# A change to a kernel

A Trainium2 kernel in raw Bass. Each change is traced through the code before it is run; then its result is given, and at the end why.

## The inputs

From the reference program:

~~~python
D_MODEL = 1024
BATCH = 1
SEQ = 256
DEPTH = 2
N_A = DEPTH // 2
N_B = DEPTH - N_A
HEAD_DIM = 64
MIX_WIDTH = D_MODEL
MEM_HEADS = 4
MEM_WIDTH = MEM_HEADS * HEAD_DIM
MEM_LEN = 256
CONV_CH = MIX_WIDTH - MEM_WIDTH
CONV_K = 3
NSA_HEADS = CONV_CH // HEAD_DIM
NSA_KV_GROUPS = 2
NSA_HPG = NSA_HEADS // NSA_KV_GROUPS
N_BRANCH = 3
NSA_Q_WIDTH = NSA_HEADS * HEAD_DIM
NSA_GATE_WIDTH = NSA_HEADS * N_BRANCH
CMP_LEN = 32
CMP_STRIDE = 16
CMP_HIDDEN = 256
SEL_BLOCK = 64
SEL_TOPK = 16
N_LOCAL_SEL = 2
WINDOW = 512
Q_BLOCK = 128
REL_BUCKETS = 32
REL_MAX_DIST = 1024
FF_DIM = 4 * D_MODEL
EPS = 1e-6
NEG = -1e30
FORCE_SCORE = 1e4
DEPTH_2 = 1
CHUNK = 64
NORM_EPS = 1e-6
RWKV_HEAD = 64
RWKV_WIDTH = D_MODEL
RWKV_HEADS = RWKV_WIDTH // RWKV_HEAD
DECAY_LORA = 64
AAA_LORA = 64
GATE_LORA = 128
RWKV_GN_EPS = 64e-5
RWKV_SPLITS = (RWKV_WIDTH, 2 * RWKV_WIDTH, 3 * RWKV_WIDTH, 3 * RWKV_WIDTH + DECAY_LORA, 3 * RWKV_WIDTH + DECAY_LORA + AAA_LORA)
SSD_WIDTH = 2 * D_MODEL
def setup_inputs(seed=0):
    out = dict(first_inputs(seed))
    for name, value in second_inputs(seed + 1).items():
        if name != "x":
            out[name + "_2"] = value
    return out
def setup_inputs(seed=0):
    import zlib
    import numpy as np
    out = dict(_drawn_inputs(seed))
    spreads = {}
    factors = {'b_q_gain': 5.214,
     'k_gain': 3.906,
     'mem_norm': 4.303,
     'mem_q_gain': 8.0,
     'mem_k_gain': 4.683,
     'b_gate_2': 3.558,
     'rwkv_w_decay_2': 4.713,
     'rwkv_k_k_2': 8.729,
     'rwkv_ln_g_2': 5.847,
     'rwkv_ln_b_2': 8.0,
     'ssd_norm_g_2': 3.428,
     'b_router_group_2': 38.469,
     'b_router_expert_2': 42.945,
     'cmp_pos': 2.811,
     'rwkv_r_k_2': 4.353,
     'ffn_norm_g_2': 4.361}
    for name, (base, spread) in spreads.items():
        noise = np.random.default_rng([zlib.crc32(name.encode()), seed]).standard_normal(out[name].shape)
        drawn = base * np.exp(spread * noise) if base else spread * noise
        out[name] = jnp.asarray(drawn.astype(out[name].dtype))
    for name, factor in factors.items():
        out[name] = (out[name] * factor).astype(out[name].dtype)
    return out
~~~

## The kernel

This version passes the check below. Parts that the changes do not touch are left out, as marked.

~~~python
from contextlib import ExitStack, contextmanager
import numpy as np
import concourse.bass as bass
from concourse import mybir
F32 = mybir.dt.float32
F32R = mybir.dt.float32r
BF16 = mybir.dt.bfloat16
I32 = mybir.dt.int32
ALU = mybir.AluOpType
ACT = mybir.ActivationFunctionType
AX = mybir.AxisListType
P = 128
S = 256
# ... lines 14 to 16 left out
HD = 64
# ... lines 18 to 29 left out
NC = S // CMP_S - 1
# ... lines 31 to 38 left out
SW = 2048
SH = SW // HD
SG = 4
# ... lines 42 to 46 left out
RING = 4
SLOTS = 64
FAR = 1024.0
UC = 512
# ... lines 51 to 114 left out
        _, kc, cols = self.src[n]
# ... lines 116 to 121 left out
        before = [u for u in range(n - RING, -1, -RING) if self.src[u] is not None][:1]
        assert not before or before[0] < end
        if before and before[0] in self.done:
# ... lines 125 to 127 left out
    def prefetch(self, sp, end, ahead=0):
# ... lines 129 to 132 left out
def program(nc, a, out, at, dumps=()):
    with ExitStack() as ctx:
# ... lines 135 to 157 left out
        ps = ctx.enter_context(nc.psum_tensor("ps", [P, 8, 512], F32))
# ... lines 159 to 163 left out
        def c_(name):
            lo, hi = at[name]
            return const[:, lo:hi]
        ident = c_("ident")
# ... lines 168 to 173 left out
                    def _(sp):
                        sp.dma_start(dd, t[tuple(slice(None) for _ in t.shape)]).then_inc(ds, 16)
                        sp.wait_ge(ds, 16)
# ... lines 177 to 188 left out
        def mlp_units(layer):
            v = []
            for j in range(FF // UC):
                v.append(kxn(a["w_up"][layer], 0, D, j * UC, UC))
                v.append(kxn(a["w_down"][layer], j * UC, UC, 0, D))
# ... lines 194 to 221 left out
        for e in range(NE):
# ... lines 223 to 228 stand in the diff
            loaded = sem(name + "_loaded")
            n_banks = 8
            bank = lambda j: ps[:, j % n_banks]
            nth = [sum(on_vector(i) == on_vector(j) for i in range(j + 1)) for j in range(n_jobs)]
            with meeting() as block:
                @block.tensor
                def _(pe):
                    for j in range(n_jobs):
                        if j >= n_banks:
                            b = j - n_banks
                            pe.wait_ge(free_v if on_vector(b) else free_a, nth[b])
                        produce(pe, j, bank(j)).then_inc(full, 1)
                    for u, j in dict(uses).items():
                        stream.done[u] = (full, j + 1)
                @block.vector
                def _(dve):
                    chain = Chain(dve, chain_v)
                    for j in range(n_jobs):
                        if on_vector(j):
                            dve.wait_ge(full, j + 1)
                            consume(dve, j, bank(j), chain, True).then_inc(free_v, 1)
                @block.scalar
                def _(act):
                    chain = Chain(act, chain_a)
                    for j in range(n_jobs):
                        if not on_vector(j):
                            act.wait_ge(full, j + 1)
                            consume(act, j, bank(j), chain, False).then_inc(free_a, 1)
                @block.sync
                def _(sp):
                    for dst, src in loads:
                        sp.dma_start(dst, src).then_inc(loaded, 16)
                    if uses:
                        stream.prefetch(sp, max(dict(uses)) + 1, ahead)
# ... lines 263 to 269 stand in the diff
            followed, next_hi = sem(name + "_followed"), sem(name + "_next_hi")
            half_chunks = KD // 2
            n_banks = 8
            bank = lambda j: ps[:, j % n_banks]
            nth = lambda j: sum(on_vector(i) == on_vector(j) for i in range(j + 1))
# ... lines 275 to 277 left out
            n_full = n_used = 0
            for _, _, products in units:
# ... lines 280 to 283 left out
                n_full += len(done)
                n_used += not done
                whole[1].append((full, n_full) if done else (used, n_used))
            with ExitStack() as on:
# ... lines 288 to 302 left out
                def programme(split_w, split_h, empty, later=None, split_next=None):
# ... lines 304 to 311 left out
                    for n in range(len(units)):
# ... lines 313 to 315 left out
                        if early and n == len(units) - 1:
# ... lines 317 to 325 left out
                with meeting() as block:
                    if on_pool:
                        @block.gpsimd
                        def _(pool):
# ... lines 330 to 335 stand in the diff
                                for step, (job, kind, c0, width, t, first, last) in \
                                        [(s, p) for s in steps(2 * n + half) for p in products]:
# ... lines 338 to 342 left out
                                    if half == 0 and first and job >= n_banks:
                                        b = job - n_banks
                                        pe.wait_ge(free_v if on_vector(b) else free_a, nth(b))
# ... lines 346 to 357 left out
                                    if last and half == 1:
# ... lines 359 to 364 stand in the diff
                        def split_w(n, s):
# ... lines 366 to 374 left out
                        def empty(j):
                            if not on_vector(j):
                                act.wait_ge(full, j + 1)
                                consume(act, j, bank(j), chain, False).then_inc(free_a, 1)
                            if act_then:
                                act.wait_ge(free_v, nth(j))
                                act_then(act, j).then_inc(followed, 1)
                        def split_next():
                            w, raw, u = early
# ... lines 384 to 388 left out
                    def _(dve):
# ... lines 390 to 400 left out
                        def empty(j):
                            if on_vector(j):
                                dve.wait_ge(full, j + 1)
                                consume(dve, j, bank(j), chain, True).then_inc(free_v, 1)
                        def later(j):
                            dve.wait_ge(followed, j + 1)
                            dve_then(dve, j, chain)
                        def split_next():
                            w, raw, u = early
# ... lines 410 to 412 left out
                        programme(split_w, split_h, empty, later if dve_then else None, split_next)
                    @block.sync
                    def _(sp):
                        for dst, source in loads:
                            sp.dma_start(dst, source).then_inc(loaded, 16)
                        for n, (u, _, _) in enumerate(units):
                            stream.done[u] = (w_lo, 2 * (n + 1) + 2)
                        stream.prefetch(sp, units[-1][0] + 1, ahead)
                        if loads:
                            sp.wait_ge(loaded, 16 * len(loads))
# ... lines 423 to 474 left out
        for name, _, n in gain_rows:
# ... lines 476 to 479 left out
        def gain(name, i=0, n=HD):
            lo = g_at[name][0] + i
            return gains[:, lo:lo + n]
# ... lines 483 to 491 left out
        def opening(mem, rows, table, hb, kn, kv, sq, st):
# ... lines 493 to 506 left out
            on_pool = [r for r in row_list if r[0]]
            x_banks = [4, 5, 6, 7, 0, 1, 2, 3]
            keys = lambda l: kv[:, l, :, 0:MW]
            with meeting() as block:
# ... lines 511 to 642 left out
                def _(pe):
# ... lines 644 to 665 left out
                    pe.wait_ge(rows_landed, 16 * len(on_pool))
# ... lines 667 to 669 left out
                    pe.matmul(ps[0:NH, 6, :], table[0:NBK + 1, :], c_("hot")[0:NBK + 1, :],
# ... lines 671 to 691 left out
        def norm(name, src, outs, scaled=None, sync=None):
            with ExitStack() as on:
# ... lines 694 to 701 left out
                with meeting() as block:
# ... lines 703 to 718 left out
                    def _(dve):
# ... lines 720 to 726 left out
                        for c in range(KD):
# ... lines 728 to 731 left out
                            for n, (gname, g0, (hi, lo)) in enumerate(in_parts):
                                dve.wait_ge(led, c * len(in_parts) + n + 1)
                                dve.scalar_tensor_tensor(lo[:, c, :], ps[:, c, 0:S], col(gname, g0 + c),
# ... lines 735 to 740 stand in the diff
                            pe.transpose(ps[:, c, 0:P], scaled[:, 0, c * P:(c + 1) * P], ident)
                        pe.wait_ge(scaled_a, 1)
                        for c in range(KD):
                            pe.transpose(ps[:, c, P:S], scaled[:, 1, c * P:(c + 1) * P], ident).then_inc(turned, 1)
                    @block.gpsimd
                    def _(pool):
                        pool.wait_ge(squares, NT)
                        pool.tensor_scalar(stat[:, 0, :], stat[:, 0, :], EPS, None, ALU.add).then_inc(squares, 1)
                        pool.wait_ge(squares, NT + 1)
                        pool.tensor_tensor(stat[:, 1, :], stat[:, 0, :], c_("minus_half")[:, 0:NT], ALU.pow)\
                            .then_inc(rooted, 1)
                    @block.sync
# ... lines 753 to 761 stand in the diff
                        act.activation(sq, src, ACT.Square, scale=HD ** -0.5 / k).then_inc(sums, 1)
                    for n, (dst, src, sq, st, g, k) in enumerate(items):
                        act.wait_ge(means, 2 * n + 2)
                        act.activation(st[:, 1], st[:, 0], ACT.Sqrt).then_inc(roots, 1)
                @block.vector
                def _(dve):
                    for n, (dst, src, sq, st, g, k) in enumerate(items):
# ... lines 769 to 772 left out
                    for dst, src in copies:
                        dve.tensor_copy(dst, src)
                    at = 0
                    for n, (dst, src, sq, st, g, k) in enumerate(items):
# ... lines 777 to 788 left out
        def attention(name, items, cat, cT=None):
            n = len(items)
# ... lines 791 to 794 left out
            for i, it in enumerate(items):
# ... lines 796 to 798 left out
            small = any(it["kind"] == "c" for it in items)
            deep = 3
            with ExitStack() as on:
# ... lines 802 to 815 left out
                def segments(buf, i):
                    it = items[i]
                    return buf[:, i % deep, 0:2 * it["per"]]
                def packed(i):
                    it = items[i]
                    return probs[:, i % deep, 0:2 * it["per"] * it["keys"]]
                with meeting() as block:
                    @block.tensor
                    def _(pe):
                        def scores(i):
                            it = items[i]
                            if i >= 2:
                                if items[i - 2]["kind"] == "mem":
# ... lines 829 to 834 left out
                        def turn(i):
                            it = items[i]
# ... lines 837 to 847 left out
                        def values(i):
                            it = items[i]
# ... lines 850 to 856 left out
                                p_t = cT[:, it["t"], b * P:(b + 1) * P] if where == "c" else pT[:, i % 2, b * P:(b + 1) * P]
                                mm = pe.matmul(dst, v, p_t, start=begin, stop=end)
# ... lines 859 to 867 stand in the diff
                                values(i - 1)
                    @block.vector
                    def _(dve):
                        chain = Chain(dve, chain_sem)
                        def maxima(i):
                            it = items[i]
# ... lines 874 to 904 left out
                        def scale(i):
                            it = items[i]
# ... lines 907 to 922 left out
                        def take(i):
                            it = items[i]
# ... lines 925 to 941 left out
                    def _(act):
                        def exps(i):
                            it = items[i]
# ... lines 945 to 988 left out
        def add_projection(name, u0, src, early=None):
# ... lines 990 to 1010 left out
                def _(pe):
                    for c in range(chunks):
                        if c >= 8:
                            pe.wait_ge(left, c - 7)
                        for t in range(NT):
                            mm = pe.transpose(ps[:, c % 8, t * P:(t + 1) * P], src[:, t, c * P:(c + 1) * P], ident)
                        mm.then_inc(turned, 1)
                @block.scalar
                def _(act):
                    for c in range(chunks):
                        act.wait_ge(turned, c + 1)
                        act.activation(pair[0][:, c, :], ps[:, c % 8, 0:S], ACT.Copy, scale=scale(c) if scale else 1.0)\
                            .then_inc(led, 1)
                @block.vector
                def _(dve):
                    for c in range(chunks):
                        dve.wait_ge(led, c + 1)
                        dve.scalar_tensor_tensor(pair[1][:, c, :], ps[:, c % 8, 0:S], scale(c) if scale else 1.0,
                                                 pair[0][:, c, :].bitcast(F32), ALU.mult, ALU.subtract)\
                            .then_inc(left, 1)
        def close_sums(pe, closed=None):
            nought = c_("noughts").bitcast(BF16)
# ... lines 1033 to 1037 left out
        def mlp(layer, h_both, w_first):
# ... lines 1039 to 1047 left out
            ups, rest, rect, squared, hid_hi, hid_lo, downs, closed, w_hi, w_lo = \
                (sem(f"mlp{layer}_{s}") for s in ("ups", "rest", "summed", "squared", "hid_hi", "hid_lo", "downs",
# ... lines 1050 to 1052 left out
            with ExitStack() as on:
# ... lines 1054 to 1068 left out
                with meeting() as block:
                    @block.tensor
                    def _(pe):
                        nought = c_("noughts").bitcast(BF16)
# ... lines 1073 to 1107 left out
                    def _(act):
# ... lines 1109 to 1131 left out
                        act.activation(begun[:, 0:1], c_("noughts")[0:1, 0:1], ACT.Copy).then_inc(w_hi, 2)
# ... lines 1133 to 1140 left out
                    def _(dve):
# ... lines 1142 to 1161 left out
                        dve.tensor_copy(begun[:, 1:2], c_("noughts")[0:1, 0:1]).then_inc(w_lo, 2)
# ... lines 1163 to 1175 left out
                    def _(sp):
                        stream.prefetch(sp, u0)
                        with sp.Fori(0, trips - 1) as i:
                            for n in range(RING):
                                sp.wait_ge(w_lo, i * (body * pieces) + 2 * (n + 1))
                                sp.dma_start(stream.view(u0 + n), (up_v, down_v)[n % 2][i + 1, n // 2])\
                                    .then_inc(stream.sems[n], 16)
                        for n in range(RING):
                            stream.done[u0 + n_units - RING + n] = (w_lo, (trips - 1) * body * pieces + 2 * (n + 1))
                        stream.issued = u0 + n_units
                        stream.prefetch(sp, u0 + n_units)
        def conv_layer(kn, first):
            with ExitStack() as on:
# ... lines 1189 to 1213 left out
                def query_norm(dve, t, chain):
# ... lines 1215 to 1218 left out
                    g = gain("mem_q_gain").unsqueeze(1).broadcast_to(shape)
# ... lines 1220 to 1232 left out
                def query_roots(pool, taken, nth):
                    for t in range(NT):
                        pool.wait_ge(taken, nth(q_job + t))
                        pool.tensor_scalar(st[:, 0, t], st[:, 0, t], 1.0, EPS * HD, ALU.mult, ALU.add)\
                            .then_inc(q_added, 1)
                        pool.wait_ge(q_added, t + 1)
# ... lines 1239 to 1245 stand in the diff
                        src = (qn[:, t], kn[:, 1, t])[of]
# ... lines 1247 to 1252 left out
                early = mlp_first(0, first)
                add_projection("out0", unit["out0"], cat, early)
                return early[0]
        def memory_queries(layer, q, qT):
            with ExitStack() as on:
                qn = sb("mq_n", [P, NT, MW], on=on)
# ... lines 1259 to 1265 stand in the diff
            return dict(
                kind="mem", t=t, per=2, keys=M, factors=[], taker="scalar",
                scores=[(a_, k * M, M, qT[rows(a_), k, t * P:(t + 1) * P], mem_kT[rows(a_), layer, k, :])
                        for k in range(2) for a_ in range(2)],
                values=[(chunk0 + k, a_, mem_v[:, layer, kt, (2 * k + a_) * HD:(2 * k + a_ + 1) * HD],
# ... lines 1271 to 1278 left out
        def shared_kv(sh, hkv):
            with ExitStack() as on2:
# ... lines 1281 to 1303 left out
                    return copy(eng, vector, kv[:, t, second * 2 * P:(second + 1) * 2 * P], bank[:, 0:2 * P])
                stage("kv", 2 + 2 * NT, produce, consume, on_vector=lambda j: j < 2 or j % 2 == 0,
# ... lines 1306 to 1311 stand in the diff
                            for g in range(G):
                                for part in range(2):
                                    src = pair[:, i, g, part * CMP_S:part * CMP_S + NC * CMP_S]\
                                        .rearrange("p (c l two) -> p l c two", c=NC, two=2)[:, :, :, 0]
                                    pos = col("cmp_pos", i * CMP_L // 2 + part * half, half)
                                    dve.tensor_tensor(flat[:, i, part * half:(part + 1) * half, g * NC:(g + 1) * NC],
                                                      src, pos.unsqueeze(2).broadcast_to([P, half, NC]), ALU.add)
# ... lines 1319 to 1326 left out
                stage("cmp1", 2, mlp1, lambda eng, j, bank, chain, vector:
                      eng.activation(hidden[:, j, :], bank[0:G * NC, 0:CMP_H], ACT.Gelu_apprx_tanh),
                      on_vector=lambda j: False, uses={u1: 0, u1 + 1: 1})
# ... lines 1330 to 1355 left out
                stage("cmp2", 2, mlp2, take2, on_vector=lambda j: True)
                sq = sb("kn_sq", [P, 3, NT, G, HD], on=on2)
                st = sb("kn_st", [P, 3, 2, NT, G], on=on2)
                items = [([cdup[:, :, w].unsqueeze(1) for w in range(2)], kc[:, :, :, :], sq[0:NC, 2, 0:1],
                          st[0:NC, 2, :, 0:1], gain("k_gain", 0)[0:NC, :], 1.0)]
                for b in range(2):
                    src = heads(kv[:, :, 2 * b * P:(2 * b + 1) * P])
                    items.append(([dup[:, b, :, :, w] for w in range(2)], src, sq[:, b], st[:, b],
                                  gain("k_gain", (1 + b) * HD), 1.0))
                head_norm("kn", items, copies=[(sh["v"][b][:, :, :], kv[:, :, (2 * n + 1) * P:(2 * n + 2) * P])
# ... lines 1366 to 1384 left out
        def nsa_layer(sh, first):
            with ExitStack() as on:
# ... lines 1387 to 1426 left out
                items = []
# ... lines 1428 to 1466 left out
                early = mlp_first(1, first)
                add_projection("out1", unit["out1"], cat, early)
                return early[0]
        def rwkv(by_a):
            with ExitStack() as on:
# ... lines 1472 to 1477 left out
                with ExitStack() as on2:
# ... lines 1479 to 1488 left out
                    split_stage("rwkv_in", feature_products(u0, n_ch), consume, hT, on_vector=lambda j: True,
# ... lines 1490 to 1508 left out
                with meeting() as block:
                    @block.tensor
                    def _(pe):
                        for n in range(CH):
                            for c in range(RC):
                                for hp in range(2):
                                    mm = pe.matmul(ps[rows(hp), n, c * CT:(c + 1) * CT], y_of[rows(hp), n, c, :],
                                                   c_("ident64")[rows(hp), :], start=True, stop=True)
                            mm.then_inc(turned, 1)
                    @block.scalar
                    def _(act):
                        for n in range(CH):
                            act.wait_ge(turned, n + 1)
                            act.activation(pair[0][:, :, n * CT:(n + 1) * CT],
                                           ps[:, n].rearrange("p (c s) -> p c s", c=RC), ACT.Copy).then_inc(led, 1)
                    @block.vector
                    def _(dve):
                        for n in range(CH):
                            dve.wait_ge(led, n + 1)
                            part = slice(n * CT, (n + 1) * CT)
                            dve.tensor_tensor(pair[1][:, :, part], ps[:, n].rearrange("p (c s) -> p c s", c=RC),
                                              pair[0][:, :, part].bitcast(F32), ALU.subtract)
                project("up_rwkv", unit["up_rwkv"], None, by_a, pair=pair)
        def rwkv_prepare(on, lora, r, k, v, w_da, w_g, qr, bh, kh, kk, carry, bonus, gate):
# ... lines 1533 to 1548 left out
            ident64 = c_("ident64")
# ... lines 1550 to 1553 left out
            wide = lambda v, n: v.unsqueeze(2).broadcast_to([P, n, S])
            chunks = lambda z, h: part(z, h).rearrange("p c (n s) -> p (c n) s", n=CH)
# ... lines 1556 to 1569 stand in the diff
                            mm = pe.matmul(ps[:, 4, t * RH + 2 * c:t * RH + 2 * c + 2], tmp[:, c, t * P:(t + 1) * P],
                                           c_("headsel"), start=True, stop=True)
                    mm.then_inc(lengths, 1)
                    pe.wait_ge(up_out, 2 * RC)
                    for n in range(CH):
                        for c in range(RC):
                            for hp in range(2):
# ... lines 1577 to 1582 stand in the diff
                            for t in range(NT):
                                lo = (c % 2) * S + t * P
# ... lines 1585 to 1637 left out
                def _(dve):
# ... lines 1639 to 1642 left out
                    for c in range(RC):
                        dve.wait_ge(up_out, 2 * c + 1)
                        last = dve.tensor_tensor_scan(sums[:, c * CH:(c + 1) * CH, :].rearrange("p n s -> p (n s)"),
                                                      c_("restart"), dec[:, c, :], 0.0, ALU.mult, ALU.add)
# ... lines 1647 to 1681 left out
                def _(pool):
                    chain = Chain(pool, chain_p)
                    chain(pool.tensor_scalar(keep[:, :], col("k_a", 0, RC), -1.0, 1.0, ALU.mult, ALU.add))
                    for c in range(RC):
                        pool.wait_ge(up_out, 2 * c + 2)
                        last = pool.tensor_scalar(kh[:, c, :], aa[:, c, :], col("k_a", c), keep[:, c:c + 1],
                                                  ALU.mult, ALU.add)
                    last.then_inc(khat, 1)
        def rwkv_chunks(on, v, r, k, gate, bonus, qr, bh, kh, kk, carry):
# ... lines 1691 to 1792 left out
                def _(pe):
                    for n, (g, p, s) in enumerate(order):
                        if s >= 0:
                            pe.wait_ge(taken, n - 1)
                            products(pe, g, p, s).then_inc(made, 1)
# ... lines 1798 to 1856 left out
            with meeting() as block:
                @block.tensor
                def _(pe):
                    for n in range(CH):
                        for s in range(3):
                            for p in range(2):
                                if s == 2:
                                    pe.wait_ge(seq_taken, at_step[(n, 1, p)])
                                if (n, s, p) in at_step:
                                    if before(n, s, p):
                                        pe.wait_ge(seq_taken, before(n, s, p))
                                    sequence(pe, n, s, p).then_inc(seq_made, 1)
                        for p in range(2):
# ... lines 1870 to 1875 stand in the diff
                    wide = lambda z: z.unsqueeze(2).broadcast_to([P, RC, HD])
                    def step(n, s, p):
# ... lines 1878 to 1933 left out
        def ssd(keep):
            HG = SH // SG
            GW = SW // SG
            with ExitStack() as on:
# ... lines 1938 to 1941 left out
                with ExitStack() as on2:
                    dts = sb("ssd_dt", [SH, 6, S], on=on2)
                    xT = sb("ssd_xT", [P, SW // P, S], on=on2)
                    nx, nb = SW // P, 2 * SG
                    n_raw = 3
                    raws = sb("ssd_raw", [P, n_raw, S], on=on2)
                    part = lambda j: xT[:, j, :] if j < nx else bc[:, j - nx, :]
                    chunk_bank = lambda j: ps[:, (j // 2) % 6, (j % 2) * S:(j % 2 + 1) * S]
                    full, raw_out, tapped, tap_chain, opened, x_turned, xs_out = \
                        (sem("xbc_" + s) for s in ("full", "raw_out", "tapped", "tap_chain", "opened", "x_turned", "xs_out"))
# ... lines 1952 to 1962 left out
                    with meeting() as block:
                        @block.tensor
                        def _(pe):
# ... lines 1966 to 1980 left out
                            def turn_x(i4):
                                pe.wait_ge(opened, 4 * i4 + 4)
                                for t in range(NT):
                                    if i4:
                                        pe.wait_ge(xs_out, 2 * i4 + t - 1)
# ... lines 1986 to 1991 left out
                            for n in range(6):
                                unit_products(n)
                                if 1 <= n <= nx // 4:
                                    turn_x(n - 1)
                            pe.wait_ge(dt_made, 1)
                            pe.wait_ge(xs_out, nx // 2 - 1)
                            for i, src in enumerate((z_, u_)):
                                for t in range(NT):
# ... lines 2000 to 2005 stand in the diff
                                if n < 2:
# ... lines 2007 to 2016 left out
                            def first_tap(j):
# ... lines 2018 to 2020 left out
                                act.activation(part(j), chunk_bank(j), ACT.Identity, bias=col("ssd_conv_b", j),
                                               scale=col("ssd_conv_w", 3 * (nx + nb) + j))
# ... lines 2023 to 2027 left out
                            def take_x(i4):
                                for t in range(NT):
                                    act.wait_ge(x_turned, 2 * i4 + t + 1)
                                    act.activation(xs[:, t, i4 * 512:(i4 + 1) * 512], ps[:, 6 + t], ACT.Copy)\
                                        .then_inc(xs_out, 1)
# ... lines 2033 to 2039 left out
                            for n in range(6):
# ... lines 2041 to 2047 left out
                                if 2 <= n <= nx // 4 + 1:
# ... lines 2049 to 2055 left out
                        def _(dve):
# ... lines 2057 to 2070 left out
                            def other_taps(j):
                                dve.wait_ge(raw_out, j + 1)
                                d = part(j)
                                for tap in (2, 1, 0):
                                    back = 3 - tap
                                    last = dve.scalar_tensor_tensor(d[:, back:], raws[:, j % n_raw, 0:S - back],
                                                                    col("ssd_conv_w", tap * (nx + nb) + j), d[:, back:],
# ... lines 2078 to 2113 left out
                        def _(sp):
                            stream.done[ud] = (dt_full, 1)
                            for n in range(6):
                                stream.done[u0 + n] = (w_lo, 2 * (n + 1) + 1)
                            stream.prefetch(sp, u0 + 3)
                            sp.wait_ge(dt_made, 1)
                            sp.dma_start(acs_row, u_).then_inc(row_out, 16)
                            stream.prefetch(sp, u0 + 6)
                            sp.wait_ge(row_out, 16)
# ... lines 2123 to 2145 left out
                incl = c_("strict_incl")[:, P:]
                per_head = lambda z: z.rearrange("p (h d) -> p h d", d=HD)
                wide = lambda z: z.unsqueeze(2).broadcast_to([P, HG, HD])
                with meeting() as block:
                    @block.sync
                    def _(sp):
                        for q in range(2 * SG):
                            if q >= 2:
                                sp.wait_ge(segs, (q - 1) * HH)
                            sp.dma_start(acs[:, q % 2, :, :], bass.AP(acs_row.tensor, q * HH * S, [[0, P], [1, HH * S]])
                                         .rearrange("p (h s) -> p h s", h=HH)).then_inc((rows_in, rows_in2)[q % 2], 16)
                        for g in range(SG):
                            stream.done[uz + g] = (z_made, NT * (g + 1))
                        stream.prefetch(sp, uz + SG)
                    @block.tensor
                    def _(pe):
# ... lines 2162 to 2172 left out
                        for g in range(SG):
# ... lines 2174 to 2179 stand in the diff
                            if g >= 2:
# ... lines 2181 to 2248 left out
                    def _(pool):
                        for g in range(SG):
                            pool.wait_ge(means, g + 1)
                            pool.tensor_tensor(st[:, 1, g], st[:, 0, g], c_("minus_half")[:, 0:NT], ALU.pow)\
                                .then_inc(roots, 1)
                    @block.vector
                    def _(dve):
# ... lines 2256 to 2272 left out
                        def weigh(h):
# ... lines 2274 to 2286 left out
                        def skipped(g):
                            for t in range(NT):
                                chain(dve.tensor_tensor(per_head(xd[:, t, :]), per_head(xs[:, t, g * GW:(g + 1) * GW]),
                                                        wide(gain("d_skip", g * HG, HG)), ALU.mult))
# ... lines 2291 to 2315 left out
                        for h in range(SH):
# ... lines 2317 to 2321 left out
                            weigh(h)
# ... lines 2323 to 2348 left out
        def merge(by_a, by_b, bias, gates):
            with ExitStack() as on:
# ... lines 2351 to 2353 left out
                def weigh(dve, j, chain):
# ... lines 2355 to 2359 left out
                        dve.tensor_tensor(part(by_a), part(by_a), src, ALU.add)
                split_stage("gate", token_products(ug, 4), lambda eng, j, bank, chain, vector:
# ... lines 2362 to 2368 stand in the diff
                add_projection("out2", unit["out2"], mT)
        NR = NG + NE
# ... lines 2371 to 2380 left out
        def router(flag, scaled, h_tok, rank, wr, gate_parts, eye, rows, stored):
            with ExitStack() as on:
# ... lines 2383 to 2405 left out
                before = c_("strict_incl")[:, 0:P]
                with meeting() as block:
                    @block.tensor
                    def _(pe):
# ... lines 2410 to 2412 left out
                        nought = c_("noughts").bitcast(BF16)
                        for b in range(4, 8):
                            pe.matmul(ps[:, b], nought[:, 0:P], nought[:, 0:UC], start=True, stop=False)
                        pe.wait_ge(feature_out, 1)
# ... lines 2417 to 2422 stand in the diff
                        pe.matmul(ps[:, 2, NE:2 * NE], before, flat(mask, 1), start=False, stop=True)\
# ... lines 2424 to 2429 left out
                        pe.matmul(ps[0:1, 0, S:S + 1], c_("ones")[:, 0:1], late_any[:, :], start=True,
# ... lines 2431 to 2445 left out
                    def _(dve):
# ... lines 2447 to 2464 left out
                        first_max(gsel[:, :, :], gl, s1[:, 0, :], c_("desc4"), shape4, None, s1[:, 1, :])
# ... lines 2466 to 2479 left out
                        first_max(one[:, 0], pr[:, :, :], s1[:, 0, :], c_("desc8"), shape8, None, s1[:, 1, :])
                        chain(dve.tensor_scalar(t8[:, :, :], one[:, 0], -2.0, None, ALU.mult))
                        chain(dve.tensor_tensor(left[:, :, :], pr[:, :, :], t8[:, :, :], ALU.add))
                        first_max(one[:, 1], left[:, :, :], s1[:, 2, :], c_("desc8"), shape8, None, s1[:, 1, :])
# ... lines 2484 to 2528 left out
                    def _(sp):
                        sp.wait_ge(taken, 1)
                        sp.dma_start(gate_row, rows[:, :]).then_inc(stored, 16)
# ... lines 2532 to 2540 left out
        def experts_stage(h_tok, rank_col, more, landed_more, gate_parts, eye, rows_stored, final_row, final_landed):
# ... lines 2542 to 2547 left out
            with ExitStack() as on:
# ... lines 2549 to 2579 left out
                with meeting() as block:
# ... lines 2581 to 2641 left out
                    def _(act):
# ... lines 2643 to 2650 left out
                        act.activation(y_hi[:, :], c_("noughts"), ACT.Copy).then_inc(y_out, 1)
# ... lines 2652 to 2657 left out
                    def _(dve):
# ... lines 2659 to 2692 left out
                        dve.tensor_copy(y_lo[:, :], c_("noughts")).then_inc(y_rest, 1)
                        dve.tensor_copy(spread[:, 1, :], c_("noughts")[:, 0:S]).then_inc(spread_ready, 1)
# ... lines 2695 to 2707 left out
                    def _(sp):
                        stream.prefetch(sp, u0)
                        sp.dma_start(final_row[:, :], everywhere(a["final_norm_g_2"], D)).then_inc(final_landed, 16)
                        sp.wait_ge(rows_stored, 16)
                        for n in range(n_slots, 3 * NE):
                            e, kind = divmod(n - n_slots, 3)
                            sp.wait_ge(lowered if kind == 2 else grown, e + 1)
                            sp.dma_start(slot(n), stream.src[u0 + n][0]).then_inc(landed(n), 16)
# ... lines 2716 to 2771 left out
                    def _(act):
                        with act.If(any_late(act)):
                            with act.Fori(0, trips) as i:
                                for b in range(body):
                                    for m in range(nb):
                                        act.wait_ge(grown, i * (body * 2 * nb) + (b * 2 * nb + m + 1))
                                        act.activation(both(act_, m), ps[:, m], ACT.Silu).then_inc(opened, 1)
# ... lines 2779 to 2824 left out
        def final_norm(row, landed):
            with ExitStack() as on:
# ... lines 2827 to 2831 left out
                with meeting() as block:
                    @block.sync
                    def _(sp):
                        for t in range(NT):
                            sp.wait_ge(done, t + 1)
                            sp.dma_start(out[0, t * P:(t + 1) * P, :], y[:, t, :]).then_inc(stored, 16)
                        sp.wait_ge(stored, 16 * NT)
                    @block.scalar
                    def _(act):
                        act.activation(sq[:, 0, :], x[:, 0, :], ACT.Square, scale=D ** -0.5, accum_out=st[:, 0, 0:1])\
                            .then_inc(sums, 1)
                    @block.vector
                    def _(dve):
                        dve.scalar_tensor_tensor(sq[:, 1, :], x[:, 1, :], 1.0 / D, x[:, 1, :], ALU.mult, ALU.mult,
                                                 accum_out=st[:, 0, 1:2]).then_inc(sums, 1)
                        dve.wait_ge(rooted, 1)
                        dve.wait_ge(landed, 16)
                        for t in range(NT):
                            dve.scalar_tensor_tensor(y[:, t, :], x[:, t, :], st[:, 1, t:t + 1], row[:, :],
                                                     ALU.mult, ALU.mult).then_inc(done, 1)
                    @block.gpsimd
                    def _(pool):
                        pool.wait_ge(sums, NT)
                        pool.tensor_scalar(st[:, 0, :], st[:, 0, :], EPS, None, ALU.add).then_inc(sums, 1)
                        pool.wait_ge(sums, NT + 1)
                        pool.tensor_tensor(st[:, 1, :], st[:, 0, :], c_("minus_half")[:, 0:NT], ALU.pow).then_inc(rooted, 1)
# ... lines 2858 to 2862 left out
        ahead = ctx.enter_context(ExitStack())
# ... lines 2864 to 2944 left out
~~~

## The check

Each version is built for the chip and then run in the instruction-level simulator with its race detector on. The run must end, and the outputs must be finite and agree with the reference within bounds. A version can fail by a data race, a semaphore race, a deadlock, NaN or inf, wrong values, a read of memory that it has not written, or a refusal by the build. The simulator fills memory that was never written with NaN and refuses most reads of bytes that still belong to an earlier tile. The race detector takes semaphore waits and drains, with what follows from them, as order. Queue order serves between TensorE's matmuls and transposes, except in the row-tile case below; on another engine it does not order a compute instruction's write after an earlier compute instruction's read, whatever the distance. It also counts as data races, when nothing orders them, two engines on one PSUM bank and 32-partition quadrant, reads included; two matmuls from different row tiles of one tiling mode into one bank and quadrant; and two Pool instructions in which different Q7 cores both read or both write the same 16 partitions, the cores being counted from each operand's start partition. A wait on an engine's compute instruction covers its earlier compute instructions. Most reads of SBUF or PSUM bytes last written under another tensor's name are refused, padding included.

## Change 1, to the kernel above

~~~diff
--- before.py
+++ after.py
@@ -223,6 +223,10 @@
             experts += [(a["w_exp_gate_2"][e], KD, DE), (a["w_exp_up_2"][e], KD, DE), (a["w_exp_down_2"][e], DE // P, D)]
         plan("moe", *experts)
         stream.count()
+        def keep_warm(pe, n, bank=7):
+            nought = c_("noughts").bitcast(BF16)
+            for _ in range(n):
+                pe.matmul(ps[:, bank], nought[:, 0:P], nought[:, 0:UC], start=True, stop=True)
         def stage(name, n_jobs, produce, consume, on_vector=lambda j: j % 2 == 0, uses=(), loads=(), ahead=0):
             full, free_v, free_a = sem(name + "_full"), sem(name + "_free_v"), sem(name + "_free_a")
             chain_v, chain_a = sem(name + "_chain_v"), sem(name + "_chain_a")
@@ -263,7 +267,7 @@
                     if loads:
                         sp.wait_ge(loaded, 16 * len(loads))
         def split_stage(name, units, consume, src, pair=None, depth=3, on_vector=lambda j: j % 2 == 0, loads=(),
-                        act_then=None, dve_then=None, on_pool=None, early=None, ahead=0):
+                        act_then=None, dve_then=None, on_pool=None, early=None, ahead=0, warm_after=0):
             full, used, free_v, free_a = (sem(f"{name}_{s}") for s in ("full", "used", "free_v", "free_a"))
             w_hi, w_lo, h_hi, h_lo = (sem(f"{name}_{s}") for s in ("w_hi", "w_lo", "h_hi", "h_lo"))
             chain_v, chain_a, loaded = sem(name + "_chain_v"), sem(name + "_chain_a"), sem(name + "_loaded")
@@ -330,6 +334,7 @@
                             on_pool(pool, free_v, nth)
                     @block.tensor
                     def _(pe):
+                        keep_warm(pe, 8)
                         for n, (u, first_chunk, products) in enumerate(units):
                             for half in range(2):
                                 _, w = piece(2 * n + half)
@@ -359,6 +364,10 @@
                                         mm.then_inc(full, 1)
                                 if half == 0 or not products[-1][6]:
                                     mm.then_inc(used, 1)
+                        if warm_after:
+                            quiet = max(0, n_full - n_banks)
+                            pe.wait_ge(free_v if on_vector(quiet) else free_a, nth(quiet))
+                            keep_warm(pe, warm_after, quiet % n_banks)
                     @block.scalar
                     def _(act):
                         chain = Chain(act, chain_a)
@@ -735,6 +744,7 @@
                                                          hi[:, c, :].bitcast(F32), ALU.mult, ALU.subtract)
                     @block.tensor
                     def _(pe):
+                        keep_warm(pe, 11)
                         for c in range(KD):
                             if c % 4 == 0:
                                 pe.wait_ge(scaled_v, c // 4 + 1)
@@ -753,9 +763,12 @@
                     def _(sp):
                         if sync:
                             sync(sp)
-        def head_norm(name, items, copies=()):
+        def head_norm(name, items, copies=(), warm=26):
             sums, means, roots, scale = (sem(f"{name}_{s}") for s in ("squares", "means", "roots", "scale"))
             with meeting() as block:
+                @block.tensor
+                def _(pe):
+                    keep_warm(pe, warm)
                 @block.scalar
                 def _(act):
                     for dst, src, sq, st, g, k in items:
@@ -859,9 +872,12 @@
                             mm.then_inc(given, 1)
                         for i in range(min(2, n)):
                             scores(i)
+                        keep_warm(pe, 8)
                         for i in range(n + 1):
                             if i + 2 < n:
                                 scores(i + 2)
+                            if 0 < i < 3 and n > 2:
+                                keep_warm(pe, 4)
                             if i < n:
                                 turn(i)
                             if i:
@@ -1239,7 +1255,7 @@
                         pool.tensor_tensor(st[:, 1, t], st[:, 0, t], c_("minus_half")[:, 0:MH], ALU.pow)\
                             .then_inc(q_roots, 1)
                 split_stage("a_in", units, consume, hT, on_vector=lambda j: j >= nconv, on_pool=query_roots,
-                            ahead=RING - 1)
+                            ahead=RING - 1, warm_after=20)
                 def turn(pe, j, bank):
                     of, pair = divmod(j, MW // P)
                     for t in range(NT):
@@ -1259,7 +1275,7 @@
                 sq = sb("mq_sq", [P, NT, MW], on=on)
                 st = sb("mq_st", [P, 2, NT, MH], on=on)
                 head_norm(f"mq{layer}", [([heads(qn)], heads(q), heads(sq), st,
-                                          gain("mem_q_gain", layer * HD), HD ** -0.5)])
+                                          gain("mem_q_gain", layer * HD), HD ** -0.5)], warm=12)
                 turn_into(f"mq_turn{layer}", qn, MW // P, qT)
         def memory_item(layer, t, qT, chunk0, empty):
             rows = lambda parity: slice(parity * HD, (parity + 1) * HD)
@@ -1306,6 +1322,9 @@
                       uses={u0: 1 + NT, u0 + 1: 1 + 2 * NT})
                 half = CMP_S // 2
                 with meeting() as block:
+                    @block.tensor
+                    def _(pe):
+                        keep_warm(pe, 10)
                     @block.vector
                     def _(dve):
                         for i in range(2):
@@ -1556,14 +1575,18 @@
             with meeting() as block:
                 @block.tensor
                 def _(pe):
+                    keep_warm(pe, 9)
                     pe.wait_ge(opened, 1)
                     for j in range(2 * RC):
                         c, which = divmod(j, 2)
+                        if j == 4:
+                            keep_warm(pe, 14)
                         lo = which * LORA
                         if j >= 4:
                             pe.wait_ge(up_out, j - 3)
                         pe.matmul(ps[:, j % 4, 0:S], w_da[lo:lo + LORA, c * P:(c + 1) * P], lora[lo:lo + LORA, 0, :],
                                   start=True, stop=True).then_inc(up, 1)
+                    keep_warm(pe, 8)
                     pe.wait_ge(squared, 2)
                     for t in range(NT):
                         for c in range(RC):
@@ -1577,6 +1600,7 @@
                                 mm = pe.matmul(ps[head(hp), n, tok(c)], v[head(hp), c, tok(n)], ident64[head(hp), :],
                                                start=True, stop=True)
                         mm.then_inc(v_turned, 1)
+                    keep_warm(pe, 6)
                     pe.wait_ge(inverted, 1)
                     for b in range(4):
                         for c in (2 * b, 2 * b + 1):
@@ -1870,6 +1894,7 @@
                             if n:
                                 pe.wait_ge(y_out, 2 * (n - 1) + p + 1)
                             outputs(pe, n, p).then_inc(y_made, 1)
+                    keep_warm(pe, 28, 0)
                 @block.vector
                 def _(dve):
                     chain = Chain(dve, work)
@@ -2000,6 +2025,7 @@
                                     lo = (i * NT + t) * SH
                                     mm = pe.transpose(ps[:, 6, lo:lo + SH], src[:, t * P:(t + 1) * P], ident[0:SH, 0:SH])
                             mm.then_inc(dt_turned, 1)
+                            keep_warm(pe, 24)
                         @block.scalar
                         def _(act):
                             def split_w(n, s):
@@ -2174,6 +2200,7 @@
                             pe.matmul(ps[:, g, 0:S], bc[:, g, 0:P], bc[:, SG + g, :], start=True, stop=True)
                             pe.matmul(ps[:, g, S:3 * P], bc[:, g, P:], bc[:, SG + g, P:], start=True, stop=True)\
                                 .then_inc(cb_made, 1)
+                        keep_warm(pe, 14)
                         pe.wait_ge(cb_taken, SG)
                         for g in range(SG):
                             w = stream.arrived(pe, uz + g)
@@ -2362,7 +2389,7 @@
                             eng.tensor_tensor(gate_of(j), bank, bias[:, cols_of(j)], ALU.add),
                             hT, on_vector=lambda j: True,
                             act_then=lambda act, j: act.activation(gate_of(j), gate_of(j), ACT.Sigmoid),
-                            dve_then=weigh)
+                            dve_then=weigh, warm_after=26)
             with ExitStack() as on:
                 mT = sb("mergedT", [P, KD, S], on=on)
                 turn_into("merge_turn", by_a, KD, mT)
@@ -2417,6 +2444,7 @@
                         for t in range(NT):
                             mm = pe.transpose(ps[:, 1, t * NR:(t + 1) * NR], lgT[:, t * P:(t + 1) * P], ident[0:NR, 0:NR])
                         mm.then_inc(logits_in, 1)
+                        keep_warm(pe, 28)
                         pe.wait_ge(masked, NT)
                         pe.matmul(ps[:, 2, 0:NE], before, flat(mask, 0), start=True, stop=True)
                         pe.matmul(ps[:, 2, NE:2 * NE], c_("ones"), flat(mask, 0), start=True, stop=False)
~~~

### Trace

1. The hunks, in diff order.
- New helper `keep_warm(pe, n, bank=7)`: n matmuls of `noughts` into all 512 columns and 128 partitions of one bank, with no wait and no increment.
- `split_stage` signature: `warm_after=0`.
- `split_stage` PE head: 8 matmuls, bank 7.
- `split_stage` PE tail: a wait on `free_v`/`free_a`, then bank `quiet % n_banks`.
- `norm`: 11, bank 7.
- `head_norm`: a new tensor block, 26 by default, bank 7.
- `attention`: 8 after the first scores, and 4 at i = 1 and 2, bank 7.
- `a_in`: `warm_after=20`. `mq`: `warm=12`.
- `shared_kv`: a new tensor block, 10, bank 7.
- `rwkv_prepare`: 9, 14, 8, 6, bank 7.
- `rwkv_chunks`: 28, bank 0.
- `ssd` first block: 24, bank 7, after `dt_turned`.
- `ssd` second block: 14, bank 7.
- `gate`: `warm_after=26`.
- `router`: 28, bank 7, after `logits_in`.

2. Operands of `keep_warm`. `c_("noughts").bitcast(BF16)` with `nought[:, 0:P]` and `nought[:, 0:UC]` is the form the router already issues into `ps[:, b]`. Stationary is 128 columns, moving is 512, output is 512 fp32 = 2048 bytes, one bank. The Trainium skill's PSUM page puts one matmul output within one bank, so the instruction is legal. What remains per call includes whether ACT or DVE can still be touching the bank.

3. `split_stage` head. Does bank 7 have a reader at that moment? `bank(j)` is `ps[:, j % 8]`; bank 7 is first consumed for job 7 after `full` reaches 8, and that increment is on a PE instruction after the eight zero matmuls. TensorE matmuls complete in program order, so job 7's `start` write lands later. The body of `meeting()` is left out; its join between blocks is what the existing reuse of banks rests on.

4. `split_stage` tail. With, for example, n_full = 12: quiet = 4, bank 4, used by jobs 4 only (job 12 does not exist). With n_full = 16: quiet = 8, bank 0, whose users are jobs 0 and 8. With n_full = 6: quiet = 0, bank 0, job 0. In every case the quiet job is the last user of its bank. `nth(quiet)` counts jobs on that same engine up to it, and the increment comes from its `consume`. For `gate`, `act_then` works on `gate_of(j)` in SBUF. The wait orders the last reader; the condition can be met since consumers do not depend on the tail. This closes.

5. `norm`. The PE later transposes into `ps[:, c, ...]`, c = 0 to 7, and readers wait for `turned` or `led`. The zero matmuls precede these in PE order. Lines 703 to 718 are left out; the printed lines show no PSUM reader of bank 7 earlier.

6. `head_norm` and `shared_kv`. The sources are `kv`, `kc`, `q`, SBUF buffers as far as printed; the DVE work in the compression block is on `pair` and `flat`. No reader of bank 7 is printed beside these matmuls.

7. `attention`. At i = 1 the order is scores(3), 4 zero matmuls, turn(1), values(0); at i = 2 it is scores(4), 4 zero matmuls, turn(2), values(1). Bank 7 would be hit if scores, turn(0) or values(0) used it. The bank indices stand in left-out lines, so nothing is concluded.

8. `rwkv_prepare`. The up products use `j % 4`, banks 0 to 3; lengths use bank 4; turned v uses `ps[head(hp), n, ...]`, n = 0 to 3 with CHUNK 64 and S 256. The loop over b = 0 to 3 after `inverted` comes behind all four calls. Bank 7 has no printed user before the last call.

9. `rwkv_chunks`, bank 0 after the last `outputs`. The bank used by `sequence` and `outputs` is left out; open, not counted.

10. `ssd` first block. Which banks are in use? `chunk_bank` gives `(j // 2) % 6`, banks 0 to 5. `take_x` reads `ps[:, 6 + t]`, so banks 6 and 7, and `turn_x` waits on `xs_out` for their reuse. The new call writes bank 7. Is the last ACT read of bank 7 finished by then?
 Counts: SW = 2048, so nx = 16 and i4 runs 0 to 3. ACT increments `xs_out` once per (i4, t): i4 = 0 gives 1 and 2; i4 = 2 gives 5 (bank 6) and 6 (bank 7); i4 = 3 gives 7 (bank 6) and 8 (bank 7).
 PE calls `turn_x(3)` at n = 4. There `pe.wait_ge(xs_out, 2 * i4 + t - 1)` is 5 for t = 0 and 6 for t = 1: correct for the previous readers.
 After n = 5, PE has `pe.wait_ge(dt_made, 1)` and `pe.wait_ge(xs_out, nx // 2 - 1)`, which is 7. That covers ACT's read of bank 6 with t = 0, enough for the old transposes into `ps[:, 6, lo:lo + SH]`. It does not cover the eighth increment, ACT's read `ps[:, 6 + 1]` at i4 = 3.

11. Could something else order that read? Between the wait for 7 and `keep_warm(pe, 24)` stand only transposes into bank 6 and `mm.then_inc(dt_turned, 1)`. ACT's read with t = 1 waits for `x_turned` 8, satisfied by PE already, and starts after the t = 0 activation issues. So `xs_out` = 7 is precisely the moment when the bank 7 read is next or in flight. Could `dt_made` cover it? Its producer is left out, but it is waited for before `xs_out` 7; had it followed the eighth read, the wait for 7 would order nothing. SP too takes `dt_made` before fetching further units. No printed line carries 8 to PE.
 The PSUM page says a TensorE write and a ScalarE read on one bank and quadrant at once raise a collision. The zero matmul covers all four quadrants, and can also zero x columns 1536 to 2047 of the second token tile.

12. `ssd` second block. Products go to `ps[:, g]`, banks 0 to 3; 14 zero matmuls into bank 7 precede `cb_taken`. No printed reader there.

13. `router`. Banks 4 to 7 were opened with zeros, `start=True, stop=False`. Another zero write with `start=True` on bank 7 meets what these matmuls left open with `stop=False`; not decided.

14. Weighing. The finding of steps 10 and 11 is an unordered PE write against ACT's eighth `take_x` read of bank 7; order is missing on every schedule, and the detector reports it whatever the timing. Wrong values could follow from the same place, but the race comes first. Steps 7, 9 and 13 stay open and would mostly be the same kind. The forecast is a data race on PSUM bank 7 in the first `ssd` block.

Verdict before the run: it fails with a data race (chance of passing: 6 in 100).

### Result

The version failed with a data race.

~~~text
PsumBankConflict: PSUM bank conflict (core 0): PE WRITE(ps) and the earlier Activation READ(ps) both use PSUM bank 7, partitions 0-31, and nothing orders them: the earlier instruction is Activation instruction #527 and engine PE is only synchronized with Activation instructions through #526.
Prior Instruction I-9479 : ACT Activation wait:S[xbc_x_turned_137_5]>=8 out=[dt.float32@ssd_x_set+3584:[[4096, 128], [1, 512]]] in=[dt.float32@ps_set+3584:[[4096, 128], [1, 512]], 0, 1, 0] func=ActivationFunctionType.Copy  update:S[xbc_xs_out_137_6]++1
Current Instruction I-9276 :  PE Matmult out=[dt.float32@ps_set+3584:[[4096, 128], [1, 512]]] in=[dt.bfloat16@const_set+4064:[[5088, 128], [1, 512]], dt.bfloat16@const_set+4064:[[5088, 128], [1, 128]]] start_tensor_calc=True stop_tensor_calc=True tile_size=(128, 128) tile_position=(0, 0) 
~~~

## Why change 1 failed

Another version passed the same check. Against the failing version:

~~~diff
--- before.py
+++ after.py
@@ -2025,6 +2025,7 @@
                                     lo = (i * NT + t) * SH
                                     mm = pe.transpose(ps[:, 6, lo:lo + SH], src[:, t * P:(t + 1) * P], ident[0:SH, 0:SH])
                             mm.then_inc(dt_turned, 1)
+                            pe.wait_ge(xs_out, nx // 2)
                             keep_warm(pe, 24)
                         @block.scalar
                         def _(act):
@@ -2444,7 +2445,7 @@
                         for t in range(NT):
                             mm = pe.transpose(ps[:, 1, t * NR:(t + 1) * NR], lgT[:, t * P:(t + 1) * P], ident[0:NR, 0:NR])
                         mm.then_inc(logits_in, 1)
-                        keep_warm(pe, 28)
+                        keep_warm(pe, 28, 3)
                         pe.wait_ge(masked, NT)
                         pe.matmul(ps[:, 2, 0:NE], before, flat(mask, 0), start=True, stop=True)
                         pe.matmul(ps[:, 2, NE:2 * NE], c_("ones"), flat(mask, 0), start=True, stop=False)
~~~

The added `keep_warm(pe, 24)` writes all of `ps[:, 7]` behind too weak a wait. `take_x` does `act.activation(xs[:, t, i4 * 512:(i4 + 1) * 512], ps[:, 6 + t], ACT.Copy)` and increments `xs_out` once per (i4, t). With nx = 16 that makes eight increments; the eighth belongs to the read of bank 7 at i4 = 3, t = 1. The only printed PE wait after `turn_x(3)` that bears on `xs_out` is `pe.wait_ge(xs_out, nx // 2 - 1)`, value 7, which releases bank 6 for the dt transposes. The message names that read: I-9479 waits for `x_turned` 8 and reads offset 3584 = 7 × 512. PE is synchronized only through Activation #526, and this is #527; I-9276 is a zero matmul into the same bank.

Before the change, the printed PE lines following that wait wrote bank 6, so 7 sufficed. The added `pe.wait_ge(xs_out, nx // 2)` waits for 8 and orders the read first: a cure. The rule is in the check's statement and the skill's PSUM page: two engines on one bank and quadrant need order. On a chip an overlap raises `PSUM_COLLISION` and may corrupt the read; a matmul landing earlier would zero x columns 1536 to 2047 of the second token tile. Not run on a chip.

The trace in hindsight. The forecast was right. Steps 10 and 11 decided it: seven increments awaited, eight needed, bank 7 read by Activation; the message confirms it. The three cases of step 4 (n_full of 12, 16 and 6) hold on a recount. Steps 5, 6, 7 and 9 rested on left-out lines. The pass settles for the simulator that the calls it leaves unchanged are ordered. It does not settle the router's bank 7 call of step 13, since the passing version moved it to bank 3; whether bank 7 would have failed there was not run.

To carry over. When a matmul into another PSUM bank is added behind an existing semaphore wait, count which reader's increment that wait reaches: a count that frees one bank of an alternating pair may leave the last read of the other unordered.
